# A change to a kernel

A Trainium2 kernel in Tile. Each change is traced through the code before it is run; then its result is given, and at the end why.

## The inputs

From the reference program:

~~~python
D_MODEL = 2048
BATCH = 1
SEQ = 256
DEPTH = 1
HGRN_WIDTH = D_MODEL // 2
HGRN_HEAD_DIM = 128
HGRN_HEADS = HGRN_WIDTH // HGRN_HEAD_DIM
HGRN_CHUNK = 64
ATTN_HEAD_DIM = 64
ATTN_HEADS = (D_MODEL // 2) // ATTN_HEAD_DIM
ATTN_KV_HEADS = 4
ATTN_WIDTH = ATTN_HEADS * ATTN_HEAD_DIM
KV_WIDTH = ATTN_KV_HEADS * ATTN_HEAD_DIM
WINDOW = 128
CONV_WIDTH = D_MODEL // 2
CONV_K = 3
N_BUCKETS = 32
MAX_DISTANCE = 128
ALPHA = (2.0 * DEPTH) ** 0.25
BETA = (8.0 * DEPTH) ** -0.25
LN_EPS = 1e-5
RMS_EPS = 1e-6
SPLIT_SIZES = (
    HGRN_WIDTH, HGRN_WIDTH, HGRN_WIDTH, HGRN_WIDTH,
    ATTN_WIDTH, KV_WIDTH, KV_WIDTH, ATTN_WIDTH,
    CONV_WIDTH, CONV_WIDTH, CONV_WIDTH, CONV_WIDTH,
    D_MODEL, D_MODEL, D_MODEL,
)
N_IN = sum(SPLIT_SIZES)
kernel_name = "hybrid_hgrn2_swa_sink_shortconv_gated_merge"
_first_inputs = setup_inputs
_narrow_inputs = setup_inputs
_drawn_inputs = setup_inputs
def setup_inputs(seed: int = 0) -> dict:
    key = jax.random.key(seed)
    ks = jax.random.split(key, 13)
    nrm = jax.random.normal
    f32 = jnp.float32
    return {
        "x": nrm(ks[0], (BATCH, SEQ, D_MODEL), f32),
        "w_in": nrm(ks[1], (DEPTH, D_MODEL, N_IN), f32) * D_MODEL ** -0.5,
        "w_proj_hgrn": nrm(ks[2], (DEPTH, HGRN_WIDTH, D_MODEL), f32) * (HGRN_WIDTH ** -0.5 * BETA),
        "w_proj_attn": nrm(ks[3], (DEPTH, ATTN_WIDTH, D_MODEL), f32) * (ATTN_WIDTH ** -0.5 * BETA),
        "w_proj_conv": nrm(ks[4], (DEPTH, CONV_WIDTH, D_MODEL), f32) * (CONV_WIDTH ** -0.5 * BETA),
        "w_out": nrm(ks[5], (DEPTH, D_MODEL, D_MODEL), f32) * (D_MODEL ** -0.5 * BETA),
        "lb_param": nrm(ks[6], (DEPTH, HGRN_WIDTH), f32) * 0.5,
        "hgrn_norm_g": 1.0 + 0.02 * nrm(ks[7], (DEPTH, HGRN_WIDTH), f32),
        "attn_sinks": nrm(ks[8], (DEPTH, ATTN_HEADS), f32),
        "conv_w": nrm(ks[9], (DEPTH, CONV_K, CONV_WIDTH), f32) * CONV_K ** -0.5,
        "rel_bias": nrm(ks[10], (N_BUCKETS, ATTN_HEADS), f32) * 0.1,
        "ln_g": 1.0 + 0.02 * nrm(ks[11], (DEPTH, D_MODEL), f32),
        "ln_b": 0.02 * nrm(ks[12], (DEPTH, D_MODEL), f32),
    }
def setup_inputs(seed=0):
    import zlib
    import numpy as np
    out = dict(_first_inputs(seed))
    spreads = {}
    factors = {'w_proj_attn': 2.895,
     'hgrn_norm_g': 8.0,
     'attn_sinks': 8.0,
     'rel_bias': 8.0,
     'ln_g': 2.91,
     'ln_b': 2.906}
    for name, (base, spread) in spreads.items():
        noise = np.random.default_rng([zlib.crc32(name.encode()), seed]).standard_normal(out[name].shape)
        drawn = base * np.exp(spread * noise) if base else spread * noise
        out[name] = __import__('jax').numpy.asarray(drawn.astype(out[name].dtype))
    for name, factor in factors.items():
        out[name] = (out[name] * factor).astype(out[name].dtype)
    return out
def setup_inputs(seed=0):
    out = dict(_narrow_inputs(seed))
    wider = {'hgrn_norm_g': 5.31, 'attn_sinks': 3.42, 'ln_g': 3.27, 'ln_b': 3.27}
    for name, times in wider.items():
        mean = out[name].mean()
        out[name] = (mean + times * (out[name] - mean)).astype(out[name].dtype)
    return out
def setup_inputs(seed=0):
    import zlib
    import numpy as np
    out = dict(_drawn_inputs(seed))
    spreads = {}
    factors = {}
    for name, (base, spread) in spreads.items():
        noise = np.random.default_rng([zlib.crc32(name.encode()), seed]).standard_normal(out[name].shape)
        drawn = base * np.exp(spread * noise) if base else spread * noise
        out[name] = __import__('jax').numpy.asarray(drawn.astype(out[name].dtype))
    for name, factor in factors.items():
        out[name] = (out[name] * factor).astype(out[name].dtype)
    return out
~~~

## The kernel

This version passes the check below.

~~~python
import math
from contextlib import ExitStack
import numpy as np
import concourse.bass as bass
import concourse.tile as tile
from concourse import mybir
from concourse.masks import make_identity
F32 = mybir.dt.float32
F32R = mybir.dt.float32r
U8 = mybir.dt.uint8
AF = mybir.ActivationFunctionType
ALU = mybir.AluOpType
AX = mybir.AxisListType
P = 128
T = 256
D = 2048
KT = D // P
NC = 512
HW = 1024
HD = 128
AH = 16
DH = 64
KVH = 4
ALPHA = 2.0 ** 0.25
LN_EPS = 1e-5
RMS_EPS = 1e-6
NEG = -3.0e38
LEVELS = (4, 8, 16)
EYE, NEAR, FAR, MASKS = 0, {1: 128, 2: 192}, 320, 512
BIG = 2.0 ** 64
LN_BIG = 64.0 * math.log(2.0)
HALF = 1024
W2 = 8
WARM = 2
POOL = 512
AI, AG = 0, 2
AQ, AFG, BQ, BG, BK, BV = 0, 4, 8, 12, 16, 17
CB, CC, CX, CG = 18, 22, 26, 30
MA, MB, MC = 34, 42, 50
def hybrid_kernel(ctx, tc, a, out):
    nc = tc.nc
    PSUM = bass.MemoryType.PSUM
    const = ctx.enter_context(tc.tile_pool(name="const", bufs=1))
    rawp = ctx.enter_context(tc.tile_pool(name="rawp", bufs=3))
    hip = ctx.enter_context(tc.tile_pool(name="hip", bufs=4))
    lop = ctx.enter_context(tc.tile_pool(name="lop", bufs=4))
    w8 = ctx.enter_context(tc.tile_pool(name="w8", bufs=12))
    w4 = ctx.enter_context(tc.tile_pool(name="w4", bufs=7))
    sm = ctx.enter_context(tc.tile_pool(name="sm", bufs=4))
    drp = ctx.enter_context(tc.tile_pool(name="drp", bufs=1, space=bass.MemoryType.DRAM))
    accp = ctx.enter_context(tc.tile_pool(name="accp", bufs=4, space=PSUM))
    bgp = ctx.enter_context(tc.tile_pool(name="bgp", bufs=4, space=PSUM))
    def t8(shape, name, dt=F32):
        return w8.tile(shape, dt, tag="w8", name=name)
    def t4(shape, name, dt=F32):
        return w4.tile(shape, dt, tag="w4", name=name)
    def t2(shape, name, dt=F32):
        return w4.tile(shape, dt, tag="w2", name=name, bufs=W2)
    def bank(name):
        return bgp.tile([P, NC], F32, tag="bg", name=name)
    def f32(ap):
        return ap.bitcast(F32)
    xs = [t8([P, 4, 2, T], f"xs{i}", F32R) for i in range(4)]
    def split_to(dst, src):
        nc.scalar.copy(out=dst[:, :, 0], in_=src)
        nc.vector.tensor_sub(out=dst[:, :, 1], in0=src, in1=f32(dst[:, :, 0]))
    def load_x(k0, n):
        xr = t4([P, n, T], f"xr{k0}")
        nc.sync.dma_start(out=xr, in_=a["xT"][:, k0 : k0 + n])
        return xs[k0 // 4][:, k0 % 4 : k0 % 4 + n], xr
    tasks = []
    def pump(n=1):
        while n and tasks:
            try:
                next(tasks[0])
                n -= 1
            except StopIteration:
                tasks.pop(0)
    def load_granule(src):
        raw = rawp.tile([P, 2, HALF], F32, tag="raw", name="raw")
        nc.sync.dma_start(out=raw, in_=src.rearrange("p (s n) -> p s n", s=2))
        return raw
    def split_w(r, hi=None, lo=None):
        hi = hi if hi is not None else hip.tile([P, HALF], F32R, tag="hi", name="hi")
        lo = lo if lo is not None else lop.tile([P, HALF], F32R, tag="lo", name="lo")
        nc.scalar.copy(out=hi, in_=r)
        nc.vector.tensor_sub(out=lo, in0=r, in1=f32(hi))
        return hi, lo
    def first_granule(src, k0, pieces):
        raw = rawp.tile([P, 2 * HALF], F32, tag="raw", name="raw")
        loaded = []
        at = 0
        for n in pieces:
            x = load_x(k0 + at, n)
            c = slice(at * NC, (at + n) * NC)
            nc.sync.dma_start(out=raw[:, c], in_=src[:, c])
            loaded.append((x, c))
            at += n
        halves = []
        for x, c in loaded:
            split_to(*x)
            if c.start % HALF == 0:
                halves.append((hip.tile([P, HALF], F32R, tag="hi", name="hi"), lop.tile([P, HALF], F32R, tag="lo", name="lo")))
            w = slice(c.start % HALF, c.start % HALF + c.stop - c.start)
            split_w(raw[:, c], *[y[:, w] for y in halves[-1]])
        return halves
    def accumulators():
        return [accp.tile([P, NC], F32, tag="acc", name="acc") for _ in range(2)]
    def rows(acc, xk, hi, lo, ts, first, last):
        nc.tensor.matmul(out=acc, lhsT=xk[:, 0, ts], rhs=hi, start=first, stop=False)
        nc.tensor.matmul(out=acc, lhsT=xk[:, 1, ts], rhs=hi, start=False, stop=False)
        nc.tensor.matmul(out=acc, lhsT=xk[:, 0, ts], rhs=lo, start=False, stop=last)
    def columns(acc, xk, hi, lo, first, last):
        if not first:
            nc.tensor.matmul(out=acc[:, :T], lhsT=lo, rhs=xk[:, 0], start=False, stop=False)
        nc.tensor.matmul(out=acc, lhsT=hi, rhs=xk, start=first, stop=last)
        if first:
            nc.tensor.matmul(out=acc[:, :T], lhsT=lo, rhs=xk[:, 0], start=False, stop=False)
    def gemm(src, xs, n, major, first=None):
        acc = accumulators()
        per = HALF // n
        kt = src.shape[0] * 2 * per
        k = 0
        for g in range(src.shape[0]):
            if first:
                halves = first_granule(src[g], k, first[g])
            else:
                raw = load_granule(src[g])
            for s in range(2):
                hi, lo = halves[s] if first else split_w(raw[:, s])
                for j in range(per):
                    xk = xs[k // 4][:, k % 4]
                    for b in range(2):
                        c = slice(b * P, b * P + P)
                        if major == "rows":
                            w = slice(j * n, j * n + n)
                            rows(acc[b][:, :n], xk, hi[:, w], lo[:, w], c, k == 0, k == kt - 1)
                        else:
                            w = slice(j * n + b * P, j * n + b * P + P)
                            columns(acc[b], xk, hi[:, w], lo[:, w], k == 0, k == kt - 1)
                    k += 1
                pump()
        return acc
    def rows512(c, first=None):
        return gemm(a["w_rows"][c], xs, NC, "rows", first)
    def columns256(c):
        return gemm(a["w_cols"][c], xs, T, "columns")
    def total(out, acc, p=slice(0, P)):
        rest = sm.tile([P, T], F32, name="rest", bufs=3)
        nc.scalar.copy(out=rest[p], in_=acc[p, T:])
        nc.vector.tensor_add(out=out, in0=acc[p, :T], in1=rest[p])
    def swish(out, x, scale=1.0):
        nc.scalar.activation(out=out, in_=x, func=AF.Sigmoid)
        nc.vector.scalar_tensor_tensor(out=out, in0=x, scalar=scale, in1=out, op0=ALU.mult, op1=ALU.mult)
    def constants():
        c = {}
        c["ident"] = const.tile([P, P], F32, name="ident")
        make_identity(nc, c["ident"])
        one = t2([P, P], "one")
        nc.vector.memset(one, 1.0)
        c["ones"] = const.tile([P, P], F32R, name="ones")
        nc.vector.tensor_copy(out=c["ones"], in_=one)
        c["mhalf"] = const.tile([P, 8], F32, name="mhalf")
        nc.vector.memset(c["mhalf"], -0.5)
        c["lnw"] = const.tile([P, 1], F32, name="lneps")
        nc.vector.memset(c["lnw"], LN_EPS)
        c["mask"] = const.tile([P, MASKS], U8, name="mask")
        mask = t4([P, MASKS], "maskf")
        nc.sync.dma_start(out=mask, in_=a["mask"])
        nc.vector.tensor_copy(out=c["mask"], in_=mask)
        c["gn"] = const.tile([P, HW], F32, name="gn")
        nc.sync.dma_start(out=c["gn"], in_=a["hgrn_norm_g"].partition_broadcast(P))
        c["cw"] = const.tile([P, 8, 3], F32, name="cw")
        nc.sync.dma_start(out=c["cw"], in_=a["conv_w"])
        c["sink"] = const.tile([P, AH], F32, name="sink")
        nc.sync.dma_start(out=c["sink"], in_=a["attn_sinks"].partition_broadcast(P))
        c["nsink"] = const.tile([P, AH], F32, name="nsink")
        nc.vector.tensor_scalar_mul(c["nsink"], c["sink"], -1.0)
        lbp = sm.tile([P, 8], F32, name="lbp")
        nc.sync.dma_start(out=lbp, in_=a["lb_param"])
        e = sm.tile([P, 8], F32, name="lbe")
        nc.vector.tensor_sub(out=e, in0=lbp, in1=lbp)
        nc.scalar.activation(out=e, in_=e, func=AF.Exp)
        r = sm.tile([P, 8], F32, name="lbr")
        nc.vector.reciprocal(out=r, in_=e)
        nc.vector.tensor_mul(out=e, in0=e, in1=r)
        c["lb"] = const.tile([P, 8], F32, name="lb")
        nc.vector.tensor_sub(out=c["lb"], in0=e, in1=e)
        c["oml"] = const.tile([P, 8], F32, name="oml")
        nc.vector.tensor_scalar(out=c["oml"], in0=c["lb"], scalar1=-1.0, scalar2=1.0,
                                op0=ALU.mult, op1=ALU.add)
        return c
    def load_bias(c):
        rb = sm.tile([32, AH], F32, name="rb")
        nc.gpsimd.dma_start(out=rb, in_=a["rel_bias"])
        oh = t4([32, 384], "oh")
        nc.gpsimd.dma_start(out=oh, in_=a["onehot"])
        neg = t4([AH, 384], "neg")
        nc.gpsimd.dma_start(out=neg, in_=a["negmask"].partition_broadcast(AH))
        ps = bank("bias_ps")
        nc.tensor.matmul(out=ps[:AH, :384], lhsT=rb, rhs=oh, start=True, stop=True)
        nc.vector.tensor_add(out=neg, in0=ps[:AH, :384], in1=neg)
        dr = drp.tile([AH, 384], F32, name="bias_dr")
        nc.gpsimd.dma_start(out=dr, in_=neg)
        c["bias"] = dr
    def transpose_pairs(srcs, name):
        for i in range(0, len(srcs), 2):
            ps = bank(name)
            for j in range(2):
                for t in range(2):
                    o = (2 * j + t) * P
                    nc.tensor.transpose(out=ps[:, o : o + P], in_=srcs[i + j][t], identity=C["ident"])
            yield i, ps.rearrange("p (j t) -> p j t", j=2)
    def rows_out(acc, name, silu=False):
        y = t4([P, 2, NC], name)
        for t in range(2):
            if silu:
                swish(y[:, t], acc[t])
            else:
                nc.scalar.copy(out=y[:, t], in_=acc[t])
        return y
    def forget(hf, u, f, acc):
        for b in range(2):
            total(f[:, b], acc[b])
        nc.scalar.activation(out=f, in_=f, func=AF.Sigmoid)
        for b in range(2):
            h = 4 * hf + 2 * u + b
            nc.vector.tensor_scalar(out=f[:, b], in0=f[:, b], scalar1=C["oml"][:, h : h + 1],
                                    scalar2=C["lb"][:, h : h + 1], op0=ALU.mult, op1=ALU.add)
    def hgrn(hf, fk, q, v, gate):
        f, k = fk[:, 0], fk[:, 1]
        nc.vector.tensor_scalar(out=k, in0=f, scalar1=-1.0, scalar2=1.0, op0=ALU.mult, op1=ALU.add)
        yield
        ps_ = t8([P, 2, 4, T], "PS")
        pre, suf = ps_[:, 0], ps_[:, 1]
        big = t4([P, 4, T], "big")
        nc.vector.tensor_scalar(out=big, in0=f, scalar1=2.0**-32, scalar2=BIG, op0=ALU.is_lt, op1=ALU.mult)
        nc.vector.scalar_tensor_tensor(out=pre, in0=big, scalar=1.0, in1=f, op0=ALU.max, op1=ALU.mult)
        nc.scalar.activation(out=pre, in_=pre, func=AF.Ln)
        yield
        nc.vector.scalar_tensor_tensor(out=pre, in0=big, scalar=-LN_BIG / BIG, in1=pre, op0=ALU.mult, op1=ALU.add)
        nc.gpsimd.memset(suf, 0.0)
        yield
        st = t8([P, 4, 2, P], "st")
        nc.gpsimd.memset(st, 0.0)
        kp = t8([P, 2, 4, T], "kp")
        nc.gpsimd.memset(kp, 0.0)
        def near(e, dst, mask):
            hi, lo = t2([P, 512], "nh", F32R), t2([P, 512], "nl", F32R)
            nc.scalar.copy(out=hi, in_=e)
            nc.vector.tensor_sub(out=lo, in0=e, in1=f32(hi))
            yield
            ps = bank("near")
            nc.tensor.matmul(out=ps, lhsT=C["ones"], rhs=hi, start=True, stop=False)
            nc.tensor.matmul(out=ps, lhsT=C["ones"], rhs=lo, start=False, stop=True)
            r = mask.shape[-1]
            nc.vector.copy_predicated(out=dst, mask=mask, data=ps.rearrange("p (x b r) -> p x b r", x=dst.shape[1], r=r))
        for i in range(2):
            e = t2([P, 2, T], "e")
            nc.vector.tensor_mul(out=e, in0=q[:, 2 * i : 2 * i + 2], in1=k[:, 2 * i : 2 * i + 2])
            yield from near(e.rearrange("p h t -> p (h t)"), st[:, 2 * i : 2 * i + 2].rearrange("p h t (o r) -> p (h t) o r", o=1),
                 C["mask"][:, EYE : EYE + P].rearrange("p (a o r) -> p a o r", a=1, o=1).to_broadcast([P, 4, 1, P]))
            yield
        s01 = None
        for n, h in enumerate((1, 2, 4, 8, 16, 32, 64, 128)):
            nb = T // (2 * h)
            def halves(x, h=h):
                y = x.rearrange("p h t -> p (h t)").rearrange("p (b two r) -> p b two r", two=2, r=h)
                return y[:, :, 0], y[:, :, 1]
            qlo, qup = halves(q)
            klo, kup = halves(k)
            plo, pup = halves(pre)
            slo, sup = halves(suf)
            flo, fup = halves(f)
            qc = t2([P, 4, P], "qc")
            qv = qc.rearrange("p h t -> p (h t)").rearrange("p (b r) -> p b r", r=h)
            kk = kp[:, n % 2]
            if h == 1:
                nc.vector.tensor_mul(out=qv, in0=qup, in1=fup)
                kv = klo
            else:
                eu = t2([P, 512], "eu")
                el = t2([P, 512], "el")
                euv = eu.rearrange("p (b r) -> p b r", r=h)
                elv = el.rearrange("p (b r) -> p b r", r=h)
                nc.scalar.activation(out=euv, in_=pup, func=AF.Exp)
                nc.scalar.activation(out=elv, in_=slo, func=AF.Exp)
                nc.vector.tensor_mul(out=qv, in0=qup, in1=euv)
                kv = elv if h == 2 else halves(kk)[0]
                nc.vector.tensor_mul(out=kv, in0=klo, in1=elv)
            if h < 128:
                nc.vector.tensor_add(out=slo, in0=slo, in1=pup[:, :, h - 1 : h].to_broadcast([P, 4 * nb, h]))
                nc.vector.tensor_add(out=pup, in0=pup, in1=plo[:, :, h - 1 : h].to_broadcast([P, 4 * nb, h]))
            yield
            if h < 128:
                b = 64 // h
                dst = st.rearrange("p h t (b two r) -> p (h t) b two r", two=2, r=h)[:, :, :, 1]
            if h <= 2:
                for j in range(h):
                    e = t2([P, 512], "e")
                    nc.vector.tensor_mul(out=e.rearrange("p (b r) -> p b r", r=h), in0=qv,
                                         in1=kv[:, :, j : j + 1].to_broadcast([P, 4 * nb, h]))
                    yield from near(e, dst, C["mask"][:, NEAR[h] + 64 * j : NEAR[h] + 64 * j + 64]
                         .rearrange("p (a b r) -> p a b r", a=1, r=h).to_broadcast([P, 8, b, h]))
                    yield
                continue
            ps = bank("lev")
            if 32 <= h < 128:
                for hd in range(4):
                    for t in range(2):
                        for i in range(b):
                            s_ = slice(2 * h * i, 2 * h * i + h)
                            o = (2 * hd + t) * h
                            nc.tensor.matmul(out=ps[s_, o : o + h],
                                             lhsT=kk[:, hd, t * P + s_.start : t * P + s_.stop],
                                             rhs=qc[:, hd, t * 64 + i * h : t * 64 + i * h + h], start=True, stop=True)
                for i in range(b):
                    s_ = slice(2 * h * i, 2 * h * i + h)
                    nc.scalar.copy(out=dst[s_, :, i], in_=ps[s_, : 8 * h].rearrange("p (x r) -> p x r", x=8))
            elif h < 128:
                for hd in range(4):
                    for t in range(2):
                        o = (2 * hd + t) * 64
                        nc.tensor.matmul(out=ps[:, o : o + 64], lhsT=kk[:, hd, t * P : t * P + P],
                                         rhs=qc[:, hd, t * 64 : t * 64 + 64], start=True, stop=True)
                m = (C["mask"][:, FAR + 64 * (n - 2) : FAR + 64 * (n - 1)]
                     .rearrange("p (a b r) -> p a b r", a=1, r=h).to_broadcast([P, 8, b, h]))
                nc.vector.copy_predicated(out=dst, mask=m, data=ps.rearrange("p (x b r) -> p x b r", x=8, r=h))
            else:
                for hd in range(4):
                    nc.tensor.matmul(out=ps[:, hd * P : hd * P + P], lhsT=kk[:, hd, 0:P], rhs=qc[:, hd],
                                     start=True, stop=True)
                s01 = t2([P, 4, P], "s01")
                nc.scalar.copy(out=s01, in_=ps.rearrange("p (h t) -> p h t", h=4))
            yield
        ss = sm.tile([P, 8], F32, name="ss")
        pvs = []
        for t in range(2):
            ps = bank("pv")
            for hd in range(4):
                c = slice(hd * P, hd * P + P)
                if t:
                    nc.tensor.matmul(out=ps[:, c], lhsT=s01[:, hd], rhs=v[:, 0, c], start=True, stop=False)
                nc.tensor.matmul(out=ps[:, c], lhsT=st[:, hd, t], rhs=v[:, t, c], start=(t == 0), stop=True)
            for hd in range(4):
                sq = sm.tile([P, P], F32, name="sq", bufs=1)
                nc.scalar.activation(out=sq, in_=ps[:, hd * P : hd * P + P], func=AF.Square,
                                     accum_out=ss[:, 4 * t + hd : 4 * t + hd + 1])
            pvs.append(ps)
            yield
        nc.vector.tensor_scalar(out=ss, in0=ss, scalar1=1.0 / HD, scalar2=RMS_EPS, op0=ALU.mult, op1=ALU.add)
        rs = sm.tile([P, 8], F32, name="rs")
        nc.gpsimd.tensor_tensor(out=rs, in0=ss, in1=C["mhalf"], op=ALU.pow)
        o = t4([P, 2, NC], "oa")
        for t in range(2):
            for hd in range(4):
                c = slice(hd * P, hd * P + P)
                nc.vector.scalar_tensor_tensor(out=o[:, t, c], in0=pvs[t][:, c], scalar=rs[:, 4 * t + hd : 4 * t + hd + 1],
                                               in1=gate[:, t, c], op0=ALU.mult, op1=ALU.mult)
        yield
        outs["a"].append(t8([P, 4, 2, T], "oa", F32R))
        for i, ps in transpose_pairs([[o[:, t, h * P : h * P + P] for t in range(2)] for h in range(4)], "oaT"):
            split_to(outs["a"][hf][:, i : i + 2], ps)
            yield
    def attn(hf, q, kz, v, gate):
        bias = t8([P, 8, 256], "bias")
        dr = C["bias"]
        nc.gpsimd.dma_start(
            out=bias, in_=bass.AP(dr.tensor, dr.offset + hf * 8 * 384, [[1, P], [384, 8], [1, 256]]))
        bias = bias.rearrange("p (two x) k -> p x two k", two=2)
        yield
        yield
        y = t4([P, 4, T], "yb")
        hh = slice(8 * hf, 8 * hf + 8)
        sink = C["sink"][:, hh].rearrange("p (two x) -> p x two", two=2)
        nsink = C["nsink"][:, hh].rearrange("p (two x) -> p x two", two=2)
        for blk in range(2):
            nk = 128 * (blk + 1)
            for g in range(2):
                xx = slice(2 * g, 2 * g + 2)
                s = t4([P, 2, 2, nk], "s")
                for x in range(2):
                    if x == 0 or blk:
                        ps = bank("sc")
                    o_ = (x * 2 * nk) % NC
                    for i, (m, n) in enumerate(((0, 0), (1, 0), (0, 1))):
                        nc.tensor.matmul(out=ps[:, o_ : o_ + 2 * nk], lhsT=q[:, 2 * g + x, m, blk * P : blk * P + P],
                                         rhs=kz[n][:, hf, :, 0:nk], start=(i == 0), stop=(i == 2))
                    if blk:
                        nc.vector.scalar_tensor_tensor(
                            out=s[:, x], in0=ps.rearrange("p (two k) -> p two k", two=2), scalar=DH**-0.5,
                            in1=bias[:, 2 * g + x, :, nk - 1 :: -1], op0=ALU.mult, op1=ALU.add)
                if not blk:
                    for x in range(2):
                        nc.vector.scalar_tensor_tensor(
                            out=s[:, x], in0=ps[:, x * 256 : x * 256 + 256].rearrange("p (two k) -> p two k", two=2),
                            scalar=DH**-0.5, in1=bias[:, 2 * g + x, :, nk - 1 :: -1], op0=ALU.mult, op1=ALU.add)
                nm = sm.tile([P, 2, 2], F32, name="nm")
                nc.vector.tensor_reduce(out=nm, in_=s, op=ALU.max, axis=AX.X, negate=True)
                nc.vector.tensor_tensor(out=nm, in0=nm, in1=nsink[:, xx], op=ALU.min)
                es = sm.tile([P, 2, 2], F32, name="es")
                nc.vector.tensor_add(out=es, in0=nm, in1=sink[:, xx])
                den = sm.tile([P, 2, 2], F32, name="den")
                nc.scalar.activation(out=es, in_=es, func=AF.Exp)
                for x in range(2):
                    for w in range(2):
                        nc.scalar.activation(out=s[:, x, w], in_=s[:, x, w], func=AF.Exp, bias=nm[:, x, w : w + 1],
                                             accum_out=den[:, x, w : w + 1])
                nc.vector.tensor_add(out=den, in0=den, in1=es)
                nc.vector.reciprocal(out=den, in_=den)
                nc.vector.tensor_mul(out=s, in0=s, in1=den.rearrange("p x (w o) -> p x w o", o=1)
                                     .to_broadcast([P, 2, 2, nk]))
                yield
                yield
                yield
                pT = [t4([P, blk + 1, NC], "pT", F32R) for _ in range(2)]
                for j in range(blk + 1):
                    ps = bank("pT")
                    for x in range(4):
                        nc.tensor.transpose(out=ps[:, x * P : x * P + P], in_=s[:, x // 2, x % 2, j * P : j * P + P],
                                            identity=C["ident"])
                    nc.scalar.copy(out=pT[0][:, j], in_=ps)
                    nc.vector.tensor_sub(out=pT[1][:, j], in0=ps, in1=f32(pT[0][:, j]))
                yield
                yield
                ps = bank("pvb")
                c = slice(hf * P, hf * P + P)
                for j in range(blk + 1):
                    for i, (m, n) in enumerate(((0, 0), (1, 0), (0, 1))):
                        nc.tensor.matmul(out=ps, lhsT=v[m][:, j, c], rhs=pT[n][:, j],
                                         start=(j == 0 and i == 0), stop=(j == blk and i == 2))
                for w in range(2):
                    r = slice(64 * w, 64 * w + 64)
                    q_ = slice(blk * P, blk * P + P)
                    nc.vector.tensor_mul(out=y[r, xx, q_], in0=ps[r].rearrange("p (x two q) -> p x two q", x=2, two=2)[:, :, w],
                                         in1=gate[r, xx, q_])
                yield
        outs["b"].append(t8([P, 4, 2, T], "ob", F32R))
        split_to(outs["b"][hf], y)
    def conv(u):
        acc = columns256(CC + u)
        h = t2([P, 2, T], "hc")
        for b in range(2):
            total(h[:, b], acc[b])
        acc = columns256(CX + u)
        y = t2([P, 2, T], "yc")
        for b in range(2):
            total(y[:, b], acc[b])
        hp = t4([P, 2, T + 2], "hp")
        nc.vector.memset(hp[:, :, 0:2], 0.0)
        nc.vector.tensor_mul(out=hp[:, :, 2:], in0=h, in1=y)
        for b in range(2):
            w = C["cw"][:, 2 * u + b]
            nc.scalar.mul(out=y[:, b], in_=hp[:, b, 0:T], mul=w[:, 0:1])
            for j in (1, 2):
                nc.vector.scalar_tensor_tensor(out=y[:, b], in0=hp[:, b, j : j + T], scalar=w[:, j : j + 1],
                                               in1=y[:, b], op0=ALU.mult, op1=ALU.add)
        acc = columns256(CG + u)
        for b in range(2):
            total(h[:, b], acc[b])
        g = t2([P, 2, T], "gc")
        swish(g, h)
        nc.vector.tensor_mul(out=y, in0=y, in1=g)
        acc = columns256(CB + u)
        for b in range(2):
            total(h[:, b], acc[b])
        nc.vector.tensor_mul(out=y, in0=y, in1=h)
        if u % 2 == 0:
            outs["c"].append(t8([P, 4, 2, T], "oc", F32R))
        split_to(outs["c"][-1][:, 2 * (u % 2) : 2 * (u % 2) + 2], y)
    C = {}
    outs = {"a": [], "b": [], "c": []}
    warm = t2([P, NC], "warm")
    nc.vector.memset(warm, 0.0)
    ps = bank("warm")
    for _ in range(WARM):
        nc.tensor.matmul(out=ps, lhsT=warm[:, :P], rhs=warm, start=True, stop=True)
    first = ((1, 1, 2), (2, 2), (2, 2), (2, 2))
    for hf in range(2):
        v = rows_out(rows512(AI + hf, None if hf else first), "va")
        q = t4([P, 4, T], "qa")
        for u in range(2):
            acc = columns256(AQ + 2 * hf + u)
            qr = t2([P, 2, T], "qr")
            for b in range(2):
                total(qr[:, b], acc[b])
            swish(q[:, 2 * u : 2 * u + 2], qr, HD**-0.5)
        if hf == 0:
            C.update(constants())
        fk = t8([P, 2, 4, T], "fk")
        for u in range(2):
            forget(hf, u, fk[:, 0, 2 * u : 2 * u + 2], columns256(AFG + 2 * hf + u))
        gate = rows_out(rows512(AG + hf), "ga", silu=True)
        nc.gpsimd.tensor_mul(out=gate, in0=gate,
                             in1=C["gn"][:, hf * NC : hf * NC + NC].rearrange("p (o n) -> p o n", o=1)
                             .to_broadcast([P, 2, NC]))
        tasks.append(hgrn(hf, fk, q, v, gate))
    conv(0)
    load_bias(C)
    acc = gemm(a["w_cols"][BV], xs, T, "rows")
    vb = t4([P, 2, 2, KVH * DH], "vb", F32R)
    vb = [vb[:, i] for i in range(2)]
    for t in range(2):
        nc.scalar.copy(out=vb[0][:, t], in_=acc[t][:, 0:T])
        nc.vector.tensor_sub(out=vb[1][:, t], in0=acc[t][:, 0:T], in1=f32(vb[0][:, t]))
    acc = columns256(BK)
    kr = t2([P, 2, T], "kr")
    kz = [t8([P, 2, 2, T], f"kz{i}", F32R) for i in range(2)]
    for b in range(2):
        nc.gpsimd.memset(f32(kz[b]), 0.0)
        total(kr[:, b], acc[b])
    for w in range(2):
        r = slice(64 * w, 64 * w + 64)
        nc.scalar.copy(out=kz[0][r, :, w], in_=kr[r])
        nc.vector.tensor_sub(out=kz[1][r, :, w], in0=kr[r], in1=f32(kz[0][r, :, w]))
    for hf in range(2):
        gate = t4([P, 4, T], "gb")
        for u in range(2):
            acc = columns256(BG + 2 * hf + u)
            gr = t2([P, 2, T], "gr")
            for b in range(2):
                total(gr[:, b], acc[b])
            swish(gate[:, 2 * u : 2 * u + 2], gr)
        q = t8([P, 4, 2, T], "qb", F32R)
        for u in range(2):
            acc = columns256(BQ + 2 * hf + u)
            qr = t2([P, 2, T], "qr")
            for b in range(2):
                total(qr[:, b], acc[b])
            split_to(q[:, 2 * u : 2 * u + 2], qr)
        tasks.append(attn(hf, q, kz, vb, gate))
    for u in range(1, 4):
        conv(u)
    pump(100)
    ms = []
    branches = ((MA, "w_proj_hgrn", "a"), (MB, "w_proj_attn", "b"), (MC, "w_proj_conv", "c"))
    for d in range(8):
        m = t2([P, 2, T], "merged")
        for n, (mc, wp, br) in enumerate(branches):
            acc = columns256(mc + d)
            sg = t2([P, 2, T], "sg")
            for b in range(2):
                total(sg[:, b], acc[b])
            nc.scalar.activation(out=sg, in_=sg, func=AF.Sigmoid)
            acc = gemm(a[wp][d], outs[br], T, "columns")
            y = m if n == 0 else t2([P, 2, T], "y")
            for b in range(2):
                total(y[:, b], acc[b])
            nc.vector.tensor_mul(out=y, in0=y, in1=sg)
            if n:
                nc.vector.tensor_add(out=m, in0=m, in1=y)
        if d % 2 == 0:
            ms.append(t8([P, 4, 2, T], "m", F32R))
        split_to(ms[-1][:, 2 * (d % 2) : 2 * (d % 2) + 2], m)
    xr = [t8([P, D], f"xres{t}") for t in range(2)]
    z = xr
    for t in range(2):
        nc.scalar.dma_start(out=xr[t], in_=a["x"][t * P : t * P + P])
    lg, lb = t8([P, D], "lg"), t8([P, D], "lbt")
    nc.scalar.dma_start(out=lg, in_=a["ln_g"].partition_broadcast(P))
    nc.scalar.dma_start(out=lb, in_=a["ln_b"].partition_broadcast(P))
    stats = [sm.tile([P, 8, 6], F32, name=f"stats{t}", bufs=1) for t in range(2)]
    def residual(t, c, acc):
        nc.vector.scalar_tensor_tensor(out=z[t][:, c], in0=xr[t][:, c], scalar=ALPHA, in1=acc,
                                       op0=ALU.mult, op1=ALU.add)
        for at in range(c.start, c.stop, T):
            nc.vector.bn_stats(out=stats[t][:, at // T], in_=z[t][:, at : at + T])
    def layer_norm(t):
        mv = sm.tile([P, 2], F32, name="mv")
        nc.vector.bn_aggr(out=mv, in_=stats[t])
        neg = sm.tile([P, 1], F32, name="nmean")
        nc.vector.tensor_scalar_mul(neg, mv[:, 0:1], -1.0)
        rstd = sm.tile([P, 1], F32, name="rstd")
        nc.scalar.activation(out=rstd, in_=mv[:, 1:2], func=AF.Sqrt, bias=C["lnw"])
        nc.vector.reciprocal(out=rstd, in_=rstd)
        pools = [slice(0, POOL // 2), slice(POOL // 2, POOL)]
        for c in pools:
            nc.scalar.activation(out=z[t][:, c], in_=z[t][:, c], func=AF.Identity, bias=neg)
            nc.gpsimd.tensor_mul(out=z[t][:, c], in0=z[t][:, c], in1=lg[:, c])
        step = (D - POOL) // 3
        for c in pools[:1] + [slice(at, at + step) for at in range(POOL, D, step)] + pools[1:]:
            y = z[t][:, c]
            if c in pools:
                nc.scalar.mul(out=y, in_=y, mul=rstd)
                nc.gpsimd.tensor_add(out=y, in0=y, in1=lb[:, c])
            else:
                nc.vector.scalar_tensor_tensor(out=y, in0=y, scalar=mv[:, 0:1], in1=lg[:, c],
                                               op0=ALU.subtract, op1=ALU.mult)
                nc.vector.scalar_tensor_tensor(out=y, in0=y, scalar=rstd, in1=lb[:, c], op0=ALU.mult, op1=ALU.add)
            (nc.scalar if c in pools else nc.sync).dma_start(out=out[t * P : t * P + P, c], in_=y)
    for n in range(3):
        acc = gemm(a["w_out"][n], ms, NC, "rows")
        for t in range(2):
            residual(t, slice(n * NC, n * NC + NC), acc[t])
    parts = []
    for g in range(4):
        raw = load_granule(a["w_out"][3, g])
        for s in range(2):
            if g >= 2:
                parts.append(split_w(raw[:, s]))
            else:
                if s == 0:
                    h8, l8 = t8([P, 2, HALF], "h8", F32R), t8([P, 2, HALF], "l8", F32R)
                parts.append(split_w(raw[:, s], h8[:, s], l8[:, s]))
    for t, at, n in ((0, 0, NC), (1, 0, T), (1, T, T)):
        acc = accp.tile([P, NC], F32, tag="acc", name="acc")[:, :n]
        for k in range(KT):
            hi, lo = parts[k // 2]
            w = slice(k % 2 * NC + at, k % 2 * NC + at + n)
            rows(acc, ms[k // 4][:, k % 4], hi[:, w], lo[:, w], slice(t * P, t * P + P), k == 0, k == KT - 1)
        residual(t, slice(3 * NC + at, 3 * NC + at + n), acc)
        if at + n == NC:
            layer_norm(t)
def _weights(w, n):
    k, m = w.shape
    per = 2 * HALF // n
    return np.ascontiguousarray(
        w.reshape(k // (P * per), per, P, m // n, n).transpose(3, 0, 2, 1, 4)
    ).reshape(m // n, k // (P * per), P, 2 * HALF)
def _w_in(w):
    segment = lambda at, width: w[:, at : at + width]
    in_rows = [segment(2048, HW), segment(3072, HW)]
    in_cols = [segment(0, HW), segment(1024, HW), _paired(segment(4096, HW)), _paired(segment(5632, HW)),
               segment(5120, 256), segment(5376, 256), segment(6656, 4 * HW), segment(10752, 3 * D)]
    return (np.concatenate([_weights(x, NC) for x in in_rows]), np.concatenate([_weights(x, T) for x in in_cols]))
def _paired(w):
    k = w.shape[0]
    return w.reshape(k, 2, 2, 4, DH).transpose(0, 1, 3, 2, 4).reshape(k, HW)
def _shape_constants():
    n_buckets, max_distance = 32, 128
    dist = np.arange(128)
    exact = n_buckets // 2
    logd = (np.log(np.maximum(dist, 1).astype(np.float32) / np.float32(exact))
            / np.float32(math.log(max_distance / exact))).astype(np.float32)
    large = exact + (logd * np.float32(n_buckets - exact)).astype(np.int32)
    bucket = np.where(dist < exact, dist, np.minimum(large, n_buckets - 1))
    onehot = np.zeros((32, 384), np.float32)
    negmask = np.full((384,), NEG, np.float32)
    for r in range(128):
        onehot[bucket[r], 127 + r] = 1.0
        negmask[127 + r] = 0.0
    mask = np.zeros((P, MASKS), np.float32)
    mask[:, EYE : EYE + P] = np.eye(P)
    for c in range(64):
        for h in (1, 2):
            for j in range(h):
                mask[2 * h * (c // h) + j, NEAR[h] + 64 * j + c] = 1
        for n, h in enumerate(LEVELS):
            b = c // h
            mask[2 * h * b : 2 * h * b + h, FAR + 64 * n + c] = 1
    return onehot, negmask, mask
def kernel(**inputs):
    import concourse.bacc as bacc
    from concourse.bass_utils import run_bass_kernel_spmd
    i = {k: np.asarray(v) for k, v in inputs.items()}
    onehot, negmask, mask = _shape_constants()
    x = np.ascontiguousarray(i["x"][0])
    w_rows, w_cols = _w_in(i["w_in"][0])
    arrays = {
        "x": x,
        "xT": np.ascontiguousarray(x.T.reshape(KT, P, T).transpose(1, 0, 2)),
        "w_rows": w_rows,
        "w_cols": w_cols,
        "w_proj_hgrn": _weights(i["w_proj_hgrn"][0], T),
        "w_proj_attn": _weights(_paired(i["w_proj_attn"][0].T).T, T),
        "w_proj_conv": _weights(i["w_proj_conv"][0], T),
        "w_out": _weights(i["w_out"][0], NC),
        "lb_param": np.ascontiguousarray(i["lb_param"][0].reshape(8, P).T),
        "hgrn_norm_g": np.ascontiguousarray(i["hgrn_norm_g"][0]),
        "attn_sinks": np.ascontiguousarray(i["attn_sinks"][0]),
        "conv_w": np.ascontiguousarray(i["conv_w"][0].reshape(3, 8, P).transpose(2, 1, 0)),
        "rel_bias": np.ascontiguousarray(i["rel_bias"]),
        "ln_g": np.ascontiguousarray(i["ln_g"][0]),
        "ln_b": np.ascontiguousarray(i["ln_b"][0]),
        "onehot": onehot,
        "negmask": negmask,
        "mask": mask,
    }
    nc = bacc.Bacc("TRN2", target_bir_lowering=False, num_devices=1)
    aps = {
        k: nc.dram_tensor(f"in_{k}", v.shape, mybir.dt.from_np(v.dtype), kind="ExternalInput").ap()
        for k, v in arrays.items()
    }
    out = nc.dram_tensor("out", (T, D), F32, kind="ExternalOutput").ap()
    with tile.TileContext(nc) as tc, ExitStack() as ctx:
        hybrid_kernel(ctx, tc, aps, out)
    r = run_bass_kernel_spmd(nc, [{f"in_{k}": v for k, v in arrays.items()}], core_ids=[0])
    return r.results[0]["out"].reshape(1, T, D)
~~~

## The check

Each version is built for the chip and then run in the instruction-level simulator with its race detector on. The run must end, and the outputs must be finite and agree with the reference within bounds. A version can fail by a data race, a semaphore race, a deadlock, NaN or inf, wrong values, a read of memory that it has not written, or a refusal by the build. The simulator fills memory that was never written with NaN and refuses most reads of bytes that still belong to an earlier tile. Tile gives a tile its slot at its first write; tiles of one tag take their slots in the order in which the code first writes them, while other ready work may be reordered; a deadlock over slots is found when the kernel is built.

## Change 1, to the kernel above

~~~diff
--- before.py
+++ after.py
@@ -320,9 +320,12 @@
             elif h < 128:
                 for hd in range(4):
                     for t in range(2):
-                        o = (2 * hd + t) * 64
-                        nc.tensor.matmul(out=ps[:, o : o + 64], lhsT=kk[:, hd, t * P : t * P + P],
-                                         rhs=qc[:, hd, t * 64 : t * 64 + 64], start=True, stop=True)
+                        for i in range(4):
+                            o = (2 * hd + t) * 64 + 16 * i
+                            nc.tensor.matmul(out=ps[32 * i : 32 * i + 32, o : o + 16],
+                                             lhsT=kk[:, hd, t * P + 32 * i : t * P + 32 * i + 32],
+                                             rhs=qc[:, hd, t * 64 + 16 * i : t * 64 + 16 * i + 16],
+                                             start=True, stop=True)
                 m = (C["mask"][:, FAR + 64 * (n - 2) : FAR + 64 * (n - 1)]
                      .rearrange("p (a b r) -> p a b r", a=1, r=h).to_broadcast([P, 8, b, h]))
                 nc.vector.copy_predicated(out=dst, mask=m, data=ps.rearrange("p (x b r) -> p x b r", x=8, r=h))
~~~

### Trace

1. The diff has one hunk, in the `elif h < 128:` branch of `hgrn`. One matmul per (hd, t), writing `ps[:, o : o + 64]`, becomes four, each writing `ps[32 * i : 32 * i + 32, o : o + 16]`. `lhsT` is cut to 32 columns of `kk`, and `rhs` to 16 columns of `qc`. It touches the PSUM tile `ps = bank("lev")` (tag "bg", shape [128, 512]). Pools, tags and the `copy_predicated` line stay as they were.

2. Which trips reach the branch? `h <= 2` ends in `continue`, `32 <= h < 128` takes the first branch, and h = 128 takes the `else`. That leaves h = 4, 8, 16 (n = 2, 3, 4), with b = 16, 8, 4. The first arrival is hf = 0, h = 4.

3. The new loop by hand.
- hd=0, t=0, i=0: o=0, out partitions 0:32, columns 0:16, `kk` 0:32, `qc` 0:16.
- i=1: o=16, partitions 32:64, columns 16:32, `kk` 32:64, `qc` 16:32.
- hd=1, t=1, i=2: o=224, partitions 64:96, columns 224:240, `kk` 192:224, `qc` 96:112.
- hd=3, t=1, i=3: o=496, partitions 96:128, columns 496:512, `kk` 224:256, `qc` 112:128.
Every slice is inside its tile: 512 columns, T = 256, and 128 columns of `qc`.

4. Are the operands legal? `lhsT` is [128, 32], `rhs` is [128, 16], the output is [32, 16], all float32. The Trainium skill, TensorE: Matmul & The Clock Gate, states that the column tile follows the output's start partition, which may be 0, 32, 64 or 96. The four starts are exactly those, so the listed rule is met. The same page notes a hardware bug for quadrant 3 in its `xbus_sel` table; whether a start at 96 is refused for that reason, the Trainium skill does not say. This stays an open, smaller risk of a refusal.

5. Do the 32 matmuls disturb one another? All share the row tile at partition 0. Each has `start=True, stop=True` and overwrites. The Trainium skill, PSUM — Partial Sum Buffer, states that such a matmul clears written-bits and leaves data, and that different column tiles may use one bank together. No sum depends on a cleared bit, so this closes.

6. Are the selected values right? The mask is set by `mask[2 * h * b : 2 * h * b + h, FAR + 64 * n + c] = 1` with `b = c // h`.
- h=4: c=0 selects partitions 0:4, c=15 selects 24:28, c=16 selects 32:36, c=63 selects 120:124.
- h=8: c=15 selects 16:24, c=16 selects 32:40, c=63 selects 112:120.
- h=16: c=15 selects 0:16, c=16 selects 32:48, c=63 selects 96:112.
Since 16 is a multiple of h, column c always selects partitions in quadrant c // 16, which is the block that trip i = c // 16 writes. The selected elements equal those of the old matmul.

7. Are the matmul inputs written? `nc.gpsimd.memset(kp, 0.0)` covers all of `kp`, and `nc.vector.tensor_mul(out=qv, in0=qup, in1=euv)` covers all 512 columns of `qc`. The new slices are subsets of what was read before.

8. What does the reader of `ps` name? `data=ps.rearrange("p (x b r) -> p x b r", x=8, r=h)` spans 128 partitions and 512 columns, 65,536 elements. The new writes cover 32 × 32 × 16 = 16,384 elements, a quarter. For example, partitions 32:128 of columns 0:16 get no write under this tile. Before the change, eight writes of [128, 64] filled the tile; that covering is gone, and no memset of `ps` stands between `bank("lev")` and the read.

9. What do the other three quarters hold? Tag "bg" has four slots. Allocations in order: `warm` (1), two `near` for the diagonal (2, 3), one `near` at h=1 (4), two at h=2 (5, 6), then `lev` at h=4 (7). Each earlier tile was written over the full [128, 512] by its matmul. With six tiles over four slots, the seventh takes a slot whose bytes most likely belong to an earlier `warm` or `near` tile; an untouched slot would hold unwritten memory instead. The mask decides which elements reach `dst`, but the `data` access pattern names every element, and the check refuses a read of bytes owned by an earlier tile. The read at hf=0, h=4 falls under that rule.

10. Ordering and space. Tile makes `copy_predicated` wait on the writers of `ps`; no wait is removed, and no tile is added or grown, so no new slot cycle arises.

11. Weighing. The values would be right if the mask alone counted (step 6), and races close in steps 5 and 10. A refusal over the start at partition 96 would come first but is only possible. The uncovered read of step 9 occurs on every schedule, so the forecast is that the run stops at the first `copy_predicated` out of `lev`, on bytes this tile never wrote.

Verdict before the run: it reads memory that it has not written, or goes out of bounds (chance of passing: 12 in 100).

### Result

The version read memory that it had not written, or went out of bounds.

~~~text
RuntimeError: Attempt to read data for psum tensor lev_1281 (id: 27) accessed memory that's potentially conflicting with
  - near_990 (line 60, 
~~~

## Trying a fix

Steps 8 and 9 found this fault. The message names the read of `lev_1281` and, as owner of the bytes, `near_990`; it is cut after "line 60,". A repair can confine the read to the four written blocks, which keeps the 32 by 16 matmuls without filling unused quarters.

~~~diff
--- before.py
+++ after.py
@@ -327,7 +327,12 @@
                                              rhs=qc[:, hd, t * 64 + 16 * i : t * 64 + 16 * i + 16],
                                              start=True, stop=True)
-                m = (C["mask"][:, FAR + 64 * (n - 2) : FAR + 64 * (n - 1)]
-                     .rearrange("p (a b r) -> p a b r", a=1, r=h).to_broadcast([P, 8, b, h]))
-                nc.vector.copy_predicated(out=dst, mask=m, data=ps.rearrange("p (x b r) -> p x b r", x=8, r=h))
+                for i in range(4):
+                    s_ = slice(32 * i, 32 * i + 32)
+                    w = slice(16 * i // h, 16 * (i + 1) // h)
+                    o = FAR + 64 * (n - 2) + 16 * i
+                    m = (C["mask"][s_, o : o + 16]
+                         .rearrange("p (a b r) -> p a b r", a=1, r=h).to_broadcast([32, 8, 16 // h, h]))
+                    nc.vector.copy_predicated(out=dst[s_, :, w], mask=m,
+                                              data=ps[s_].rearrange("p (x b r) -> p x b r", x=8, r=h)[:, :, w])
             else:
                 for hd in range(4):
~~~

Copy i reads partitions 32i to 32i + 31 and columns 16i to 16i + 15 of each 64, exactly what matmul i wrote for the eight (hd, t) pairs. The mask selects nothing outside these blocks, so the values stay. No tile is added. Four copies replace one at each of three levels in two halves, 18 more in all. The remaining risk is a refusal of the sliced shapes, chiefly the size-one dimension at h = 16, or of a start at partition 96. Chance of passing: 90 in 100.

The patched version passed the check.

The run confirms that reading only each quadrant's written columns cures the fault and keeps the 32 by 16 matmuls; the patched version was not run on a chip. "the four written blocks" are 32 blocks, eight in each quadrant. The patch gives up the single `copy_predicated` per level: four replace it. A memset of `ps` before the matmuls would be another place to mend. No tile or wait on other tiles is added by hand.

## Why change 1 failed

The check counts every element that the access pattern of a `copy_predicated`'s `data` operand names, whether or not the mask keeps it, and each must be written under the tile that now owns the bytes. That rule is the check's own. Before the change, eight [128, 64] writes covered all of `ps`, so the wide `data` operand was safe. By the code, likely only the checker objects: column c is selected only in quadrant c // 16, which was written, so stale elements would not reach `dst` (not run on a chip).

The trace in hindsight. Steps 8 and 9 decided it, and both hold. Step 9 left the earlier owner open between `warm` and `near`; the message settles it as a `near` tile. Step 4 left open a refusal of the output start at partition 96: the patched version keeps the same `ps[32 * i : 32 * i + 32, o : o + 16]` and passes, so the build accepts it; the chip is not run. Step 6 had no run of its own, but the patched version pairs quadrant i with mask columns from `16 * i` and passes in the simulator.

To carry over. When a change narrows the writes into a pooled tile, compare the written region with the full access pattern of each later reader, a masked `copy_predicated` included, because its `data` operand names elements that the mask discards.
